# A change to a kernel

A Trainium2 kernel in Tile. Each change is traced through the code before it is run; then its result is given, and at the end why.

## The inputs

From the reference program:

~~~python
D_MODEL = 1024
BATCH = 1
SEQ = 512
DEPTH = 2
GRID_W = 64
Q_BLOCK = 128
ROPE_THETA = 10000.0
EPS = 1e-6
GQA_HEADS = 8
GQA_KV_HEADS = 2
GQA_GROUP = GQA_HEADS // GQA_KV_HEADS
GQA_HEAD_DIM = 64
GQA_WIDTH = GQA_HEADS * GQA_HEAD_DIM
GQA_KV_WIDTH = GQA_KV_HEADS * GQA_HEAD_DIM
MLA_HEADS = 8
MLA_Q_RANK = 256
MLA_KV_RANK = 128
MLA_NOPE_DIM = 64
MLA_ROPE_DIM = 32
MLA_V_DIM = 64
MLA_QK_DIM = MLA_NOPE_DIM + MLA_ROPE_DIM
MLA_WIDTH = MLA_HEADS * MLA_V_DIM
MIX_WIDTH = GQA_WIDTH + MLA_WIDTH
IN_SIZES = (GQA_WIDTH, GQA_KV_WIDTH, GQA_KV_WIDTH, MLA_Q_RANK, MLA_KV_RANK + MLA_ROPE_DIM)
IN_WIDTH = sum(IN_SIZES)
IN_OFFSETS = tuple(int(v) for v in np.cumsum(IN_SIZES)[:-1])
MEM_TOKENS = 256
MEM_HEADS = 4
MEM_HEAD_DIM = 128
MEM_WIDTH = MEM_HEADS * MEM_HEAD_DIM
N_EXPERTS = 16
EXPERT_FF = 512
EC_CAPACITY_FACTOR = 2
kernel_name = "hybrid_gqa_mla_memxattn_ecmoe_encoder"
_drawn_inputs = setup_inputs
def setup_inputs(seed: int = 0) -> dict:
    key = jax.random.key(seed)
    ks = iter(jax.random.split(key, 32))
    L = DEPTH
    def w(shape, fan_in):
        return jax.random.normal(next(ks), shape, jnp.float32) * fan_in ** -0.5
    def gain(shape):
        return 1.0 + 0.02 * jax.random.normal(next(ks), shape, jnp.float32)
    return {
        "x": jax.random.normal(next(ks), (BATCH, SEQ, D_MODEL), jnp.float32),
        "mem": jax.random.normal(next(ks), (BATCH, MEM_TOKENS, D_MODEL), jnp.float32),
        "ln_mix": gain((L, D_MODEL)),
        "w_in": w((L, D_MODEL, IN_WIDTH), D_MODEL),
        "gqa_q_norm": gain((L, GQA_HEAD_DIM)),
        "gqa_k_norm": gain((L, GQA_HEAD_DIM)),
        "mla_q_norm": gain((L, MLA_Q_RANK)),
        "mla_kv_norm": gain((L, MLA_KV_RANK)),
        "w_q_b": w((L, MLA_Q_RANK, MLA_HEADS * MLA_QK_DIM), MLA_Q_RANK),
        "w_kv_b": w((L, MLA_KV_RANK, MLA_HEADS * (MLA_NOPE_DIM + MLA_V_DIM)), MLA_KV_RANK),
        "out_norm_gqa": gain((L, GQA_WIDTH)),
        "out_norm_mla": gain((L, MLA_WIDTH)),
        "w_o": w((L, MIX_WIDTH, D_MODEL), MIX_WIDTH),
        "ln_mem": gain((L, D_MODEL)),
        "ln_mem_kv": gain((L, D_MODEL)),
        "w_mem_q": w((L, D_MODEL, MEM_WIDTH), D_MODEL),
        "w_mem_kv": w((L, D_MODEL, 2 * MEM_WIDTH), D_MODEL),
        "w_mem_o": w((L, MEM_WIDTH, D_MODEL), MEM_WIDTH),
        "ln_ffn": gain((L, D_MODEL)),
        "w_router": w((L, D_MODEL, N_EXPERTS), D_MODEL),
        "w_gate": w((L, N_EXPERTS, D_MODEL, EXPERT_FF), D_MODEL),
        "w_up": w((L, N_EXPERTS, D_MODEL, EXPERT_FF), D_MODEL),
        "w_down": w((L, N_EXPERTS, EXPERT_FF, D_MODEL), EXPERT_FF),
        "ln_final": gain((D_MODEL,)),
    }
def setup_inputs(seed=0):
    import zlib
    import numpy as np
    out = dict(_drawn_inputs(seed))
    spreads = {}
    factors = {'gqa_q_norm': 4.102,
     'gqa_k_norm': 3.811,
     'mla_q_norm': 3.646,
     'out_norm_gqa': 3.047,
     'out_norm_mla': 3.247,
     'ln_mem': 8.0,
     'ln_mem_kv': 8.0,
     'ln_ffn': 3.802,
     'ln_final': 2.922}
    for name, (base, spread) in spreads.items():
        noise = np.random.default_rng([zlib.crc32(name.encode()), seed]).standard_normal(out[name].shape)
        drawn = base * np.exp(spread * noise) if base else spread * noise
        out[name] = __import__('jax').numpy.asarray(drawn.astype(out[name].dtype))
    for name, factor in factors.items():
        out[name] = (out[name] * factor).astype(out[name].dtype)
    return out
~~~

## The kernel

This version passes the check below. Parts that the changes do not touch are left out, as marked.

~~~python
from contextlib import ExitStack
import numpy as np
import concourse.bass as bass
import concourse.tile as tile
from concourse import mybir
from concourse._compat import with_exitstack
F32 = mybir.dt.float32
F32R = mybir.dt.float32r
AF = mybir.ActivationFunctionType
ALU = mybir.AluOpType
AX = mybir.AxisListType
PSUM = bass.MemoryType.PSUM
P = 128
D = 1024
S = 512
L = 2
NB = S // P
ND = D // P
EPS = 1e-6
NE = 16
CAP = 64
FF = 512
EW_KEEP = 2
EW_A = 21
EW_B = (1, 8, 9, 0, 2, 3, 4, 5, 6, 10, 11, 12, 7)
NK0 = 1
V0 = 3
AFTER = 11
WARM_FROM = (8, 0)
WARM = 2
WARM_F = 15
XA = (2, 4)
MT = 6
MEM_EARLY = [0, 0, 2, 2]
OUT_EARLY = 3
KEEP_A = 2
KEEP_B = 1
RT = 3
MN = 7
MS = 10
FL_A = 1
P_BUFS = 5
B4 = 11
LA = 4
FO_SPLIT = 4
W_PRIO = 20
PT_M, PT_U, PT_N = 4, (1,), 64
POOL_M, POOL_U, POOL_N = 2, (1,), 64
EVAC_A = [(0, 1), (0, 3), (1, 1), (1, 3)]
EVAC = [(0, 1), (0, 3), (1, 1), (1, 3)]
EARLY = [(2, 2), (3, 0), (3, 2)]
@with_exitstack
def kernel_body(ctx: ExitStack, tc: tile.TileContext, a: dict, out: bass.AP):
    nc = tc.nc
    const = ctx.enter_context(tc.tile_pool(name="const", bufs=1))
    ew = ctx.enter_context(tc.tile_pool(name="ew", bufs=EW_KEEP))
    kt = ctx.enter_context(tc.tile_pool(name="kt", bufs=2))
    ps = ctx.enter_context(tc.tile_pool(name="ps", bufs=8, space=PSUM))
    hbm = ctx.enter_context(tc.tile_pool(name="hbm", bufs=1, space=bass.MemoryType.DRAM))
    uid = [0]
    def nm(s):
        uid[0] += 1
        return f"{s}_{uid[0]}"
    def bank():
        return ps.tile([P, 512], F32, tag="ps", name=nm("ps"))
    x = const.tile([P, NB, D], F32, name="x")
    ident = const.tile([P, P], F32, name="ident")
    nc.scalar.dma_start(ident, a["ident"])
    gains = const.tile([P, L, 43], F32, name="gains")
    nc.scalar.dma_start(gains, a["gains"])
    xd = a["x"].rearrange("(b p) d -> p b d", p=P)
    def load_x(i):
        nc.sync.dma_start(x[:, :, i * 256:i * 256 + 256], xd[:, :, i * 256:i * 256 + 256])
    mhalf = const.tile([P, 16], F32, name="mhalf")
    nc.gpsimd.memset(mhalf, -0.5)
    ones = const.tile([P, 1], F32, name="ones")
    nc.gpsimd.memset(ones, 1.0)
    iota = const.tile([P, S], F32, name="iota")
    fold = const.tile([P, NE], F32, name="fold")
    def late_constants():
        nc.sync.dma_start(iota, a["iota"])
        nc.sync.dma_start(fold, a["fold"])
    G_MIX, G_MEM, G_MKV, G_FFN, G_CQ, G_CKV, G_OG, G_OM = 0, 8, 16, 24, 32, 34, 35, 39
    def gain(l, base, i):
        return gains[:, l, base + i:base + i + 1]
    def rstd(pool, ss, n, width, tag="rs", eps=EPS):
        v = pool.tile([P, n], F32, tag=tag + "v", name=nm("var"), bufs=2)
        nc.vector.tensor_scalar(v, ss, 1.0 / width, eps, op0=ALU.mult, op1=ALU.add)
        r = pool.tile([P, n], F32, tag=tag, name=nm("rstd"), bufs=2)
        nc.gpsimd.tensor_tensor(out=r, in0=v, in1=mhalf[:, :n], op=ALU.pow)
        return r
    def split(dst_hi, dst_lo, src, scale=1.0):
        if isinstance(scale, float) and scale == 1.0:
            i = nc.scalar.copy(dst_hi, src)
            nc.vector.tensor_tensor(out=dst_lo, in0=src, in1=dst_hi.bitcast(F32), op=ALU.subtract)
        else:
            i = nc.scalar.activation(dst_hi, src, AF.Copy, scale=scale)
            nc.vector.scalar_tensor_tensor(out=dst_lo, in0=src, scalar=scale, in1=dst_hi.bitcast(F32),
                                           op0=ALU.mult, op1=ALU.subtract)
        return i
    class Weights:
        def __init__(self, pool, chunks):
            self.pool, self.chunks, self.made, self.dma, self.i = pool, chunks, [], [], 0
        def make(self, ahead):
            while len(self.made) < min(self.i + ahead, len(self.chunks)):
                src, nk, n = self.chunks[len(self.made)]
                raw = self.pool.tile([P, 2, 512], F32, tag="raw", name=nm("raw"), bufs=3)
                hi = self.pool.tile([P, 2, 512], F32R, tag="whi", name=nm("whi"), bufs=2)
                lo = self.pool.tile([P, 2, 512], F32R, tag="wlo", name=nm("wlo"), bufs=2)
                self.dma.append(nc.sync.dma_start(raw[:, :nk, :n], src))
                with tc.high_priority(offset=W_PRIO):
                    split(hi[:, :nk, :n], lo[:, :nk, :n], raw[:, :nk, :n])
                self.made.append((hi, lo))
        def get(self):
            self.make(2)
            self.i += 1
            return self.made[self.i - 1]
    def mm3(o, lh, ll, rh, rl, start, stop):
        nc.tensor.matmul(o, lh, rh, start=start, stop=False)
        nc.tensor.matmul(o, ll, rh, start=False, stop=False)
        nc.tensor.matmul(o, lh, rl, start=False, stop=stop)
    def square_sum(pool, junk, ss, src, n, scale=1.0):
        j = pool.tile([P, 512], mybir.dt.bfloat16, tag="junk", name=nm("junk"), bufs=1) if junk is None else junk
        nc.scalar.activation(j[:, :n], src, AF.Square, scale=scale, accum_out=ss)
    class Norm:
        def __init__(self, src):
            self.src = src
            self.ss = const.tile([P, NB, 2], F32, tag="nss", name=nm("nss"), bufs=3)
            self.v = const.tile([P, NB], F32, tag="nv", name=nm("nv"), bufs=3)
            self.r = const.tile([P, NB], F32, tag="nr", name=nm("nr"), bufs=3)
        def half(self, b, n, pool, junk=None):
            square_sum(pool, junk, self.ss[:, b, n:n + 1], self.src(b)[:, n * 512:(n + 1) * 512], 512)
        def rstd(self, b):
            ss, v = self.ss[:, b, :], self.v[:, b:b + 1]
            nc.vector.tensor_scalar(v, ss[:, 0:1], 1.0 / D, EPS, op0=ALU.mult, op1=ALU.add)
            nc.vector.scalar_tensor_tensor(out=v, in0=ss[:, 1:2], scalar=1.0 / D, in1=v, op0=ALU.mult, op1=ALU.add)
            self.last = nc.gpsimd.tensor_tensor(out=self.r[:, b:b + 1], in0=v, in1=mhalf[:, :1], op=ALU.pow)
            return self.r[:, b:b + 1]
        def apply(self, b, dst):
            nc.vector.tensor_scalar(dst, self.src(b), self.rstd(b), None, op0=ALU.mult)
    def x_norm():
        return Norm(lambda b: x[:, b, :])
    def softmax_exp(pool, s, n, groups=1, scale=None):
        m = pool.tile([P, groups], F32, tag="smm", name=nm("smm"), bufs=6)
        nc.vector.tensor_reduce(out=m, in_=s.rearrange("p (g n) -> p g n", g=groups), axis=AX.X, op=ALU.max, negate=True)
        if scale is not None:
            nc.vector.tensor_scalar(m, m, scale, None, op0=ALU.mult)
        p = pool.tile([P, 512], F32, tag="P", name=nm("P"), bufs=P_BUFS)
        z = pool.tile([P, groups], F32, tag="smz", name=nm("smz"), bufs=6)
        for g in range(groups):
            nc.scalar.activation(p[:, g * n:(g + 1) * n], s[:, g * n:(g + 1) * n], AF.Exp,
                                 bias=m[:, g:g + 1], scale=1.0 if scale is None else scale,
                                 accum_out=z[:, g:g + 1])
        return p, z
    def softmax_div(pool, p, z, n, groups=1, pool_engine=False):
        rz = pool.tile([P, groups], F32, tag="smr", name=nm("smr"), bufs=6)
        nc.vector.reciprocal(out=rz, in_=z)
        if pool_engine:
            nc.gpsimd.tensor_tensor(out=p, in0=p, in1=rz.broadcast_to([P, n]), op=ALU.mult)
            return
        for g in range(groups):
            pg = p[:, g * n:(g + 1) * n]
            nc.vector.tensor_scalar(pg, pg, rz[:, g:g + 1], None, op0=ALU.mult)
    ahead = {}
    ks2 = [[2 * i, 2 * i + 1] for i in range(4)]
    for l in range(L):
        core_s, mix_s = ExitStack(), ExitStack()
        cp = core_s.enter_context(tc.tile_pool(name=f"core{l}", bufs=1, reuse_waits="tile"))
        ap = mix_s.enter_context(tc.tile_pool(name=f"mix{l}", bufs=1, reuse_waits="tile"))
        def b4(shape, dt, n):
            return cp.tile(shape, dt, tag="b4", name=nm(n), bufs=B4)
# ... lines 172 to 180 left out
        W = Weights(cp, chunks)
        def gemm_tok(his, los, ks, n, post=()):
            acc = [bank() for _ in range(NB)]
            nk = sum(len(k) for k in ks)
            for ci, kk in enumerate(ks):
                wh, wl = W.get()
                for b in range(NB):
                    bs = slice(b * P, (b + 1) * P)
                    for j, k in enumerate(kk):
                        mm3(acc[b][:, :n], his[k][:, bs], los[k][:, bs], wh[:, j, :n], wl[:, j, :n], k == 0, k == nk - 1)
                    if (ci, b) in post:
                        post[ci, b]()
            return acc
        def transposed(xn, nblk, base, kper, also=None, lazy=False):
            his, los = [], []
            def more():
                th = b4([P, kper, nblk * P], F32R, "hTh")
                tl = b4([P, kper, nblk * P], F32R, "hTl")
                for i in range(kper):
                    d = len(his)
                    pt = bank()
                    for b in range(nblk):
                        nc.tensor.transpose(pt[:, b * P:(b + 1) * P], xn(b)[:, d * P:(d + 1) * P], ident)
                    split(th[:, i, :], tl[:, i, :], pt[:, :nblk * P], gain(l, base, d))
                    if also is not None:
                        also(d, pt[:, :nblk * P])
                    his.append(th[:, i, :])
# ... lines 208 to 213 left out
        def x_transposed(base, lazy=False):
            return transposed(lambda b: x[:, b, :], NB, base, 2, lazy=lazy)
# ... lines 216 to 225 left out
        mix_norm, ev = x_norm(), ap.tile([P, NB], F32, tag="ev", name=nm("ev"))
        def mix_rstd():
            for b in range(NB):
                for n in range(2):
                    mix_norm.half(b, n, cp)
                mix_norm.rstd(b)
            nc.vector.tensor_scalar(ev, mix_norm.v, EPS, None, op0=ALU.mult)
        tabs = {}
        qkg = ap.tile([P, 128], F32, tag="qkg", name=nm("qkg"))
        rope_m = ap.tile([P, 2, NB, 32], F32, tag="rope_m", name=nm("rope_m"))
        def rope_tables():
# ... lines 237 to 240 left out
            rope_g = ap.tile([P, 2, NB, 64], F32, tag="rope", name=nm("rope_g"))
            nc.sync.dma_start(rope_g, a["rope_g"])
            for nme, goff, sc in (("q", 0, 0.125), ("k", 64, 1.0)):
                g1 = ap.tile([P, 64], F32, tag="g1" + nme, name=nm("g1"))
                nc.gpsimd.tensor_scalar(g1, qkg[:, goff:goff + 64], sc, None, op0=ALU.mult)
                tcos = ap.tile([P, NB, 64], F32, tag="tc" + nme, name=nm("tc"))
                tsin = ap.tile([P, NB, 64], F32, tag="ts" + nme, name=nm("ts"))
# ... lines 248 to 255 left out
        qk = ap.tile([P, NB, 768], F32, tag="u12", name=nm("qk"))
        vg = ap.tile([P, NB, 128], F32, tag="vg", name=nm("vg"))
        cq = ap.tile([P, NB, 416], F32, tag="cq", name=nm("cq"))
        def rope_heads(pt, b, dst, nh, tab):
            w = nh * 64
            pt = pt[:, :w]
            j = ap.tile([P, 384], F32, tag="rsq", name=nm("rsq"))
            nc.scalar.square(j[:, :w], pt)
            ss = ap.tile([P, 8], F32, tag="rss", name=nm("rss"), bufs=2)
# ... lines 265 to 269 left out
            t1 = ap.tile([P, 384], F32, tag="rt1", name=nm("rt1"), bufs=RT)
            t1v = t1[:, :w].rearrange("p (h d) -> p h d", d=64)
            nc.vector.tensor_tensor(out=t1v, in0=pv, in1=tcos[:, b:b + 1, :].broadcast_to([P, nh, 64]), op=ALU.mult)
            t2 = ap.tile([P, 384], F32, tag="rt2", name=nm("rt2"), bufs=2)
# ... lines 274 to 280 left out
            def scale():
                for d in dst:
                    nc.vector.tensor_tensor(out=d, in0=t1v, in1=r.unsqueeze(2).broadcast_to([P, nh, 64]), op=ALU.mult)
            late.append(scale)
        late = []
        def flush(keep):
            while len(late) > keep:
                late.pop(0)()
        def q_cols(b, h0, nh):
            return [qk[:, b, h0 * 64:(h0 + nh) * 64].rearrange("p (h d) -> p h d", d=64)]
# ... lines 291 to 293 left out
        def evac_a(b):
            kc = qk[:, b, 512:768].rearrange("p (h r d) -> p h r d", h=2, r=2)
            rope_heads(acc_a[b][:, 0:128], b, [kc[:, :, r, :] for r in range(2)], 2, tabs["k"])
            rope_heads(acc_a[b][:, 256:384], b, q_cols(b, 0, 2), 2, tabs["q"])
            flush(KEEP_A)
            nc.scalar.activation(vg[:, b, :], acc_a[b][:, 128:256], AF.Copy, scale=mix_norm.r[:, b:b + 1])
# ... lines 300 to 304 left out
        def evac_b(b):
            rope_heads(acc_b[b], b, q_cols(b, 2, 6), 6, tabs["q"])
            flush(KEEP_B if b < NB - 1 else 0)
        class Unit:
            pass
        def stage_a(u):
            u.p, u.z = softmax_exp(cp, u.pair.score(u.r, u.qb), S)
        def stage_a2(u):
            softmax_div(cp, u.p, u.z, S, pool_engine=u.i % POOL_M in POOL_U and u.i < POOL_N)
        def stage_b(u):
            if u.w % 4 == 0:
                u.pair.pt = [b4([P, NB, 256], F32, "PT") for _ in range(2)]
            u.pt = u.pair.pt
            pt = bank()
            for tb in range(NB):
                nc.tensor.transpose(pt[:, tb * P:(tb + 1) * P], u.p[:, tb * P:(tb + 1) * P], ident)
            qs = slice(u.qb % 2 * P, u.qb % 2 * P + P)
            copy = nc.vector.tensor_copy if u.i % PT_M in PT_U and u.i < PT_N else nc.scalar.copy
            copy(u.pt[u.r][:, :, qs], pt.rearrange("p (t q) -> p t q", t=NB))
        def stage_c(u):
# ... lines 325 to 330 left out
            for tb in range(NB):
                for r in range(2):
                    nc.tensor.matmul(o[r * 64:r * 64 + 64, qs], u.pair.v(r, tb), u.pt[r][:, tb, :],
                                     start=tb == 0, stop=tb == NB - 1)
            if u.w == 7:
                u.pair.grp.add(o)
        class Group:
            def __init__(self, gbase, norm=None):
                self.gbase, self.norm, self.h, self.l, self.sq = gbase, norm, [], [], None
            def add(self, o):
                t = b4([P, 2, S], F32R, "oT")
                split(t[:, 0, :], t[:, 1, :], o, gain(l, self.gbase, len(self.h)))
                self.h.append(t[:, 0, :])
                self.l.append(t[:, 1, :])
                s2 = ap.tile([P, S], F32, tag="osq", name=nm("osq"), bufs=2)
                nc.scalar.square(s2, o)
                if self.sq is None:
                    self.sq = s2
                else:
                    nc.gpsimd.tensor_tensor(out=self.sq, in0=self.sq, in1=s2, op=ALU.add)
            def block(self, n, b):
# ... lines 352 to 355 left out
                for k in range(4):
                    wh, wl = self.w[k // 2]
                    mm3(acc, self.h[k][:, bs], self.l[k][:, bs], wh[:, k % 2, :], wl[:, k % 2, :], k == 0, k == 3)
                if n == 0 and b == 0:
                    pss = bank()
                    for i in range(NB):
                        nc.tensor.matmul(pss[:, i:i + 1], self.sq[:, i * P:(i + 1) * P], ones[:, 0:1], start=True,
                                         stop=True)
                    self.r = rstd(cp, pss[:, 0:NB], NB, 512, tag="ro")
                xs = x[:, b, n * 512:(n + 1) * 512]
                nc.vector.scalar_tensor_tensor(out=xs, in0=acc, scalar=self.r[:, b:b + 1], in1=xs,
                                               op0=ALU.mult, op1=ALU.add)
                if self.norm is not None:
                    self.norm.half(b, n, cp)
            def pieces(self):
                return [lambda n=n, b=b: self.block(n, b) for n in range(2) for b in range(NB)]
# ... lines 372 to 378 left out
        def prep_kk():
            kk = ap.tile([P, 2, 2, S], F32R, tag="k8", name=nm("kk"), bufs=2)
            st["kk"] = kk
            for h in range(2):
                pk = bank()
                for b in range(NB):
                    nc.tensor.transpose(pk[:, b * P:(b + 1) * P], qk[:, b, 512 + h * P:512 + h * P + P], ident)
                split(kk[:, h, 0, :], kk[:, h, 1, :], pk)
        def prep_q(hp):
            pq = bank()
            for b in range(NB):
                nc.tensor.transpose(pq[:, b * P:(b + 1) * P], qk[:, b, hp * P:(hp + 1) * P], ident)
            t = ap.tile([P, 2, S], F32R, tag="qm4", name=nm("qs"), bufs=4)
            for r in range(2):
                split(t[r * 64:r * 64 + 64, r, :], t[64 - r * 64:128 - r * 64, r, :], pq[r * 64:r * 64 + 64, :])
            st["q", hp] = t
        def pair_g(hp):
            pr = Pair()
            t, kk, kvh = st["q", hp], st["kk"], hp // 2
            def score(r, qb):
                s = bank()
                for i in range(2):
                    nc.tensor.matmul(s, t[:, r, qb * P:(qb + 1) * P], kk[:, kvh, i, :], start=i == 0, stop=i == 1)
                return s
            pr.score, pr.v, pr.grp = score, (lambda r, tb: vg[:, tb, kvh * 64:kvh * 64 + 64]), grp_g
            return pr
        def kr_rows():
            km = ap.tile([P, 2, 2, S], F32R, tag="k8", name=nm("km"), bufs=2)
            pt = bank()
            for b in range(NB):
                nc.tensor.transpose(pt[:96, b * P:(b + 1) * P], cq[:, b, 320:416], ident)
            for i in range(2):
                split(km[64:96, i, 0, :], km[64:96, i, 1, :], pt[64:96, :])
            st.setdefault("km", []).append(km)
        def mla_t():
            st["cqh"], st["cql"] = [], []
            for d in range(2):
                pt = bank()
                for b in range(NB):
                    nc.tensor.transpose(pt[:, b * P:(b + 1) * P], cq[:, b, d * P:(d + 1) * P], ident)
                t = b4([P, 2, S], F32R, "cqT")
                split(t[:, 0, :], t[:, 1, :], pt, gain(l, G_CQ, d))
# ... lines 421 to 424 left out
            for b in range(NB):
                nc.tensor.transpose(pt[:, b * P:(b + 1) * P], cq[:, b, 256:384], ident)
            split(ckvT[:, 0, :], ckvT[:, 1, :], pt, gain(l, G_CKV, 0))
            st["ckvT"] = ckvT
        def mla_q(g, b):
            if g == 0 and b == 0:
                st["qm"] = ap.tile([P, NB, 8, 96], F32, tag="u12", name=nm("qm"))
# ... lines 432 to 443 left out
            t1 = ap.tile([P, 4, 32], F32, tag="mt1", name=nm("mt1"), bufs=2)
            t2 = ap.tile([P, 4, 32], F32, tag="mt2", name=nm("mt2"), bufs=2)
# ... lines 446 to 451 left out
        def mla_kv_load():
            st["kvraw"] = b4([P, 2, 512], F32, "kvraw")
            nc.sync.dma_start(st["kvraw"], a["w_kv_b"][l])
        def mla_kv():
            wkh = b4([P, 2, 512], F32R, "wk")
            wvh = b4([P, 2, 512], F32R, "wv")
            raw = st["kvraw"]
            split(wkh[:, 0, :], wkh[:, 1, :], raw[:, 0, :])
            split(wvh[:, 0, :], wvh[:, 1, :], raw[:, 1, :])
            st["wkh"], st["wvh"] = wkh, wvh
            st["vm"] = ap.tile([P, NB, 512], F32, tag="vm", name=nm("vm"))
        def mla_v(b):
            acc = bank()
            bs = slice(b * P, (b + 1) * P)
            ckvT, wvh, vm = st["ckvT"], st["wvh"], st["vm"]
            mm3(acc, ckvT[:, 0, bs], ckvT[:, 1, bs], wvh[:, 0, :], wvh[:, 1, :], True, True)
            nc.scalar.copy(vm[:, b, :], acc)
        def prep_mk(hp):
            km, wkh, ckvT = st["km"][hp % 2], st["wkh"], st["ckvT"]
            pk = bank()
            hs = slice(hp * P, hp * P + P)
            mm3(pk, wkh[:, 0, hs], wkh[:, 1, hs], ckvT[:, 0, :], ckvT[:, 1, :], True, True)
            for i in range(2):
                split(km[0:64, i, 0, :], km[0:64, i, 1, :], pk[i * 64:i * 64 + 64, :])
        def prep_mq(h):
            qm = st["qm"]
            pq = bank()
            for b in range(NB):
                nc.tensor.transpose(pq[:96, b * P:(b + 1) * P], qm[:, b, h, :], ident)
            t = ap.tile([P, 2, S], F32R, tag="qm4", name=nm("qmT"), bufs=4)
            split(t[:96, 0, :], t[:96, 1, :], pq[:96, :], msc)
            st["qm", h] = t
        def pair_m(hp):
            pr = Pair()
            ts = [st["qm", 2 * hp + r] for r in range(2)]
            km, vm = st["km"][hp % 2], st["vm"]
            def score(r, qb):
                s = bank()
                bs = slice(qb * P, (qb + 1) * P)
                mm3(s, ts[r][:96, 0, bs], ts[r][:96, 1, bs], km[:96, r, 0, :], km[:96, r, 1, :], True, True)
                return s
            pr.score, pr.grp = score, grp_m
            pr.v = lambda r, tb: vm[:, tb, (2 * hp + r) * 64:(2 * hp + r) * 64 + 64]
            return pr
        hooks = {}
        def at(i, f):
            hooks.setdefault(i, []).append(f)
# ... lines 499 to 517 left out
        def mem_prelude():
            mn = [b4([P, D], F32, "mn") for _ in range(2)]
            norm = Norm(lambda b: mn[b])
            for b in range(2):
                nc.sync.dma_start(mn[b], a["mem"][:, b, :])
            for b in range(2):
                for n in range(2):
                    norm.half(b, n, cp)
                norm.apply(b, mn[b])
            mem_in["n"] = mn
        class Stream:
            def __init__(self, makers, hooks):
                self.makers, self.hooks, self.units, self.t = makers, hooks, [], 0
                self.n = 8 * len(makers)
# ... lines 532 to 550 left out
            def finish(self):
                last = max(self.n + LA, max(self.hooks))
                while self.t <= last:
                    self.step()
# ... lines 555 to 560 left out
        css = ap.tile([P, 2, NB], F32, tag="css", name=nm("css"))
# ... lines 562 to 564 left out
        def mla_sums(b):
            for i, sl in enumerate((slice(0, 256), slice(256, 384))):
                j = ap.tile([P, 256], F32, tag="cjunk", name=nm("cjunk"))
                c = cq[:, b, sl]
                nc.vector.scalar_tensor_tensor(out=j[:, :c.shape[-1]], in0=c, scalar=1.0, in1=c, op0=ALU.mult,
                                               op1=ALU.mult, accum_out=css[:, i, b:b + 1])
        def mla_norm():
            st["rq"] = rstd(ap, css[:, 0, :], NB, 256, tag="rcq")
            st["rkv"] = rstd(ap, css[:, 1, :], NB, 128, tag="rckv")
            kt1 = ap.tile([P, NB, 32], F32, tag="kt1", name=nm("kt1"))
            kt2 = ap.tile([P, NB, 32], F32, tag="kt2", name=nm("kt2"))
            kr = cq[:, :, 384:416]
            nc.gpsimd.tensor_tensor(out=kt1, in0=kr, in1=rope_m[:, 0], op=ALU.mult)
            nc.gpsimd.tensor_tensor(out=kt2[:, :, 0:16], in0=kr[:, :, 16:32], in1=rope_m[:, 1, :, 0:16], op=ALU.mult)
            nc.gpsimd.tensor_tensor(out=kt2[:, :, 16:32], in0=kr[:, :, 0:16], in1=rope_m[:, 1, :, 16:32], op=ALU.mult)
            nc.gpsimd.tensor_tensor(out=kr, in0=kt1, in1=kt2, op=ALU.add)
        def mla_scale(b):
            nc.vector.tensor_scalar(cq[:, b, 256:384], cq[:, b, 256:384], st["rkv"][:, b:b + 1], None, op0=ALU.mult)
# ... lines 583 to 594 left out
        ewa = moe.enter_context(tc.tile_pool(name=f"ewa{l}", bufs=EW_A, side="right", reuse_waits="tile"))
        def ring_tile():
            return ewa.tile([P, 1024], F32, tag="ew", name=nm("ew"), bufs=EW_A)
# ... lines 598 to 601 left out
            def next_gain(d, pt):
                nc.scalar.activation(mt[d // 4][:, d % 4, :], pt, AF.Copy, scale=gain(l + 1, G_MKV, d))
# ... lines 604 to 637 left out
        def out_part(n, b, ks):
            if n not in wo:
                wo[n] = [W.get() for _ in range(2)]
            if (n, b) not in early:
                early[n, b] = bank()
            acc = early[n, b]
            bs = slice(b * P, (b + 1) * P)
            for k in ks:
                wh, wl = wo[n][k // 2]
                mm3(acc, oh[k][:, bs], ol[k][:, bs], wh[:, k % 2, :], wl[:, k % 2, :], k == 0, k == 3)
            return acc
        def mem_step(i):
            if i < len(units):
# ... lines 651 to 653 left out
                for r in range(2):
                    nc.tensor.matmul(s[:, r * 256:r * 256 + 256], qT[2 * hp + r][:, bs], kT[:, 2 * hp + r, :],
                                     start=True, stop=True)
                probs[i] = softmax_exp(cp, s, 256, groups=2, scale=mem_norm.r[:, qb:qb + 1])
# ... lines 658 to 668 left out
            for j in range(4):
                nc.tensor.transpose(pt[:, j * P:(j + 1) * P], p[:, j * P:(j + 1) * P], ident)
            nc.scalar.copy(pts[0][:, :, bs], pt[:, 0:256].rearrange("p (m q) -> p m q", m=2))
            nc.vector.tensor_copy(pts[1][:, :, bs], pt[:, 256:512].rearrange("p (m q) -> p m q", m=2))
            if qb == NB - 1:
# ... lines 674 to 676 left out
                for r in range(2):
                    o = bank()
                    for m in range(2):
                        nc.tensor.matmul(o, vv[:, m, (2 * hp + r) * P:(2 * hp + r + 1) * P], pts[r][:, m, :],
                                         start=m == 0, stop=m == 1)
                    t = b4([P, 2, S], F32R, "oTm")
# ... lines 683 to 709 left out
        def next_keys(ks):
            if ks[0] == 0:
                t = kt.tile([P, 1024], F32, tag="kt", name=nm("kT"), bufs=2)
# ... lines 713 to 715 left out
            for k in ks:
                for h in range(4):
                    nc.tensor.matmul(acc[h][:, :256], wmk[k // 2][:, k % 2, h * P:(h + 1) * P], mt[k // 4][:, k % 4, :],
                                     start=k == 0, stop=k == ND - 1)
            if ks[-1] == ND - 1:
                for h in range(4):
                    nc.scalar.copy(ahead["kT"][:, h, :], acc[h][:, :256])
        def next_values(steps):
            for i in steps:
                if i == 0:
                    ahead["vacc"] = [bank() for _ in range(2)]
                k, m = i // 2, i % 2
                nc.tensor.matmul(ahead["vacc"][m], mt[k // 4][:, k % 4, m * P:(m + 1) * P], wmv[k // 2][:, k % 2, :],
                                 start=k == 0, stop=k == ND - 1)
        def next_values_out():
            t = kt.tile([P, 1024], F32, tag="kt", name=nm("vv"), bufs=2)
            ahead["vv"] = t.rearrange("p (m n) -> p m n", m=2)
            for m in range(2):
                nc.scalar.copy(ahead["vv"][:, m, :], ahead["vacc"][m])
        ffn_norm = x_norm()
        wr = cp.tile([P, ND, NE], F32, tag="wr", name=nm("wr"))
        nc.sync.dma_start(wr, a["wr"][:, l])
        wrg = cp.tile([P, ND, 32], F32, tag="wrg", name=nm("wrg"))
# ... lines 739 to 742 left out
        lgt = cp.tile([P, NB, P], F32, tag="P", name=nm("lgt"), bufs=P_BUFS)
        aff = const.tile([P, NB, 32], F32, tag="aff", name=nm("aff"))
        nc.gpsimd.memset(aff[:, :, NE:32], 0.0)
        xrows = hbm.tile([S, D], F32, name=f"xrows{l}")
        def out_block(n, b):
            acc = out_part(n, b, (2, 3) if (n, b) in early else range(4))
            xs = x[:, b, n * 512:(n + 1) * 512]
            nc.vector.tensor_tensor(out=xs, in0=acc, in1=xs, op=ALU.add)
            ffn_norm.half(b, n, cp)
            if n == 1:
                ffn_norm.rstd(b)
        ht = {}
        def features(n, b):
            if n == 0:
                ht[b] = b4([P, ND, P], F32, "rht")
            pt = bank()
            for i in range(4):
                d = n * 4 + i
                nc.tensor.transpose(pt[:, i * P:(i + 1) * P], x[:, b, d * P:(d + 1) * P], ident)
            src = pt.rearrange("p (d t) -> p d t", d=4)
            nc.scalar.copy(ht[b][:, n * 4:n * 4 + 2, :], src[:, 0:2])
            nc.vector.tensor_copy(ht[b][:, n * 4 + 2:n * 4 + 4, :], src[:, 2:4])
        def logits(n, b):
            if n == 0:
                plg[b] = bank()
            for j in range(4):
                d = n * 4 + j
                nc.tensor.matmul(plg[b][32 * j:32 * j + 32, 0:P], wrg[:, d, :], ht[b][:, d, :], start=n == 0, stop=n == 1)
            if n == 1:
                nc.scalar.copy(lgt[:, b, :], plg[b][:, 0:P])
        def scaled(b):
            nc.tensor.matmul(plg[b][:, P:P + NE], lgt[:, b, :], fold, start=True, stop=True)
        def affinity(b):
            lg, r = plg[b][:, P:P + NE], ffn_norm.r[:, b:b + 1]
            m = cp.tile([P, 1], F32, tag="am", name=nm("am"), bufs=2)
            nc.vector.tensor_reduce(out=m, in_=lg, axis=AX.X, op=ALU.max, negate=True)
            nc.vector.tensor_scalar(m, m, r, None, op0=ALU.mult)
            z = cp.tile([P, 1], F32, tag="az", name=nm("az"), bufs=2)
            plg["e"] = nc.scalar.activation(aff[:, b, 0:NE], lg, AF.Exp, bias=m, scale=r, accum_out=z)
            rz = cp.tile([P, 1], F32, tag="ar", name=nm("ar"), bufs=2)
            nc.vector.reciprocal(out=rz, in_=z)
            nc.vector.tensor_scalar(aff[:, b, 0:NE], aff[:, b, 0:NE], rz, None, op0=ALU.mult)
        def turned(b):
            if b == 0:
                plg["T"] = bank()
            h, c = 32 * (b // 2), b % 2 * P
            nc.tensor.matmul(plg["T"][h:h + 32, c:c + P], aff[:, b, :], ident, start=True, stop=True)
        def rows_out(b):
            for n in range(2):
                t = cp.tile([P, 512], F32, tag="P", name=nm("xn"), bufs=P_BUFS)
                ns = slice(n * 512, n * 512 + 512)
                with tc.issue_after(plg["e"].ins):
                    nc.scalar.activation(t, x[:, b, ns], AF.Copy, scale=ffn_norm.r[:, b:b + 1])
                with tc.issue_after(ffn_norm.last.ins):
                    nc.gpsimd.dma_start(xrows[b * P:(b + 1) * P, ns], t)
        order = [(n, b) for n in range(2) for b in range(NB)]
        for i in range(len(order) + 3):
            if i < len(order):
                out_block(*order[i])
            if 0 <= i - 1 < len(order):
                features(*order[i - 1])
            if 0 <= i - 2 < len(order):
                logits(*order[i - 2])
            if 0 <= i - 3 - NB < NB:
                scaled(i - 3 - NB)
                affinity(i - 3 - NB)
            if i - 4 >= NB:
                turned(i - 4 - NB)
        if l < L - 1:
            next_keys(range(NK0))
        turned(NB - 1)
        for b in range(NB):
            rows_out(b)
        pT = plg["T"]
        core_s.close()
        ewb = [moe.enter_context(tc.tile_pool(name=f"ewb{l}_{n}", bufs=1, reuse_waits="tile")) for n in range(len(EW_B))]
        mp = moe.enter_context(tc.tile_pool(name=f"moe{l}", bufs=1, reuse_waits="tile"))
        tk = mp.tile([64, 1024], F32, tag="xg", name=nm("tk"), bufs=3)
        wk, m8 = tk[:, 0:256], tk[:, 256:256 + CAP]
        at8 = mp.tile([64, CAP], mybir.dt.uint32, name=nm("at8"))
        tok = mp.tile([P, NE // 2], F32, name=nm("tok"))
        gate = mp.tile([P, NE // 2], F32, name=nm("gate"))
        row = mp.tile([P, NE // 2], mybir.dt.int32, name=nm("row"))
        if l < L - 1:
            next_keys(range(NK0, ND))
        idle = bank()
        def warm(behind, n):
            nc.tensor.matmul(idle[:8, 0:P], behind, ident[:behind.shape[0], :], start=True, stop=True)
            for _ in range(n):
                nc.tensor.matmul(idle[:, 0:256], x[:, 0, 0:P], x[:, 0, 0:256], start=True, stop=True)
        for i in range(CAP // 8):
            src, best = wk if i else pT[0:64, 0:256], m8[:, 8 * i:8 * i + 8]
            nc.vector.max(out=best, in_=src)
            nc.vector.max_index(out=at8[:, 8 * i:8 * i + 8], in_max=best, in_values=src)
            if i < CAP // 8 - 1:
                nc.vector.match_replace(out=wk, in_to_replace=best, in_values=src, imm_value=-1.0)
            if WARM_FROM[l] <= i < CAP // 8 - 1:
                warm(best, WARM)
        c = [tk[0:NE, 320 + CAP * i:320 + CAP * i + CAP] for i in range(5)]
        m2, t1, t2, dt, later = c
        nc.scalar.copy(m2, m8[32:32 + NE, ::-1])
        nc.vector.tensor_copy(t1, at8[0:NE, :])
        nc.vector.tensor_scalar(t2, at8[32:32 + NE, ::-1], float(S // 2), None, op0=ALU.add)
        nc.vector.tensor_tensor(out=later, in0=m2, in1=m8[0:NE, :], op=ALU.is_gt)
        nc.vector.tensor_tensor(out=dt, in0=t2, in1=t1, op=ALU.subtract)
        nc.vector.tensor_tensor(out=dt, in0=dt, in1=later, op=ALU.mult)
        nc.vector.tensor_tensor(out=t1, in0=t1, in1=dt, op=ALU.add)
        nc.vector.tensor_tensor(out=m2, in0=m2, in1=m8[0:NE, :], op=ALU.max)
        if l < L - 1:
            next_values(range(V0))
        pk = bank()
        for j, src in enumerate((t1, m2)):
            for i in range(2):
                placed = nc.tensor.matmul(pk[i * 64:i * 64 + 64, j * 8:j * 8 + 8], src, ident[0:NE, i:NE:2],
                                          start=True, stop=True)
        nc.vector.tensor_copy(row, pk[:, 0:8])
        nc.scalar.copy(tok, pk[:, 0:8])
        nc.scalar.copy(gate, pk[:, 8:16])
        use, prev = [], None
        for p in range(NE // 2 + 1):
            def pair(q, cs):
                use.extend((2 * q + i, c) for c in cs for i in range(2))
            if p < NE // 2:
                pair(p, range(4))
            if prev is not None:
                pair(prev, range(8, 12))
            if p < NE // 2:
                pair(p, range(4, 8))
            prev = p
        pre = 10 if l < L - 1 else 0
        ring = [(ew, "ew", EW_KEEP)] * EW_KEEP + [(ewa, "ew", EW_A)] * (EW_A - pre) + [(kt, "kt", 2)] * (2 if l > 0 else 0)
        early = len(ring)
        ring += [(ewb[n], "ew", 1) for n in EW_B]
        ring += [(ewa, "ew", EW_A)] * pre
        once = {len(ring): (mp, "y", 2), len(ring) + 1: (mp, "y", 2)}
        where, order = {}, []
        for u in range(len(ring) + len(once)):
            if u not in once:
                where[u] = ring[len(order)]
                order.append(u)
        loaded, used, fetched = {}, [0], []
        def load(u, slot):
            src = a["moe"][l, use[u][0], use[u][1]]
            if len(slot) == 2:
                parts = [pool.tile([P, 512], F32, tag=tag, name=nm("ew"), bufs=bufs) for pool, tag, bufs in slot]
                for i in range(2):
                    nc.sync.dma_start(parts[i], src[:, i * 512:i * 512 + 512])
            else:
                pool, tag, bufs = slot
                t = pool.tile([P, 1024], F32, tag=tag, name=nm("ew"), bufs=bufs)
                fetched.append(nc.sync.dma_start(t, src))
                parts = [t[:, i * 512:i * 512 + 512] for i in range(2)]
            loaded[u] = parts
        with tc.issue_after(W.dma[AFTER].ins):
            for u in order[:early]:
                load(u, where[u])
        for u in sorted([*once, *order[early:]]):
            with tc.issue_after(fetched[-1].ins):
                load(u, once[u] if u in once else where[u])
        def chunk(e, c):
            u = used[0]
            used[0] += 1
            assert use[u] == (e, c)
            if u not in loaded:
                load(u, ring[(u - len(ring) - len(once)) % len(ring)])
            return loaded.pop(u)
        class Experts:
            pass
        prs = [Experts() for _ in range(NE // 2)]
        for p, e in enumerate(prs):
            e.p = p
        def features_of(e, n):
            if n == 0:
                e.xg = mp.tile([P, ND, P], F32, tag="xg", name=nm("xg"), bufs=3)
            pt = bank()
            for i in range(4):
                d = n * 4 + i
                nc.tensor.transpose(pt[:, i * P:(i + 1) * P], e.rows[:, d * P:(d + 1) * P], ident)
            for i in range(4):
                d = n * 4 + i
                if e.p == 0 and i % 2:
                    nc.vector.tensor_scalar(e.xg[:, d, :], pt[:, i * P:(i + 1) * P], gain(l, G_FFN, d), None, op0=ALU.mult)
                else:
                    nc.scalar.activation(e.xg[:, d, :], pt[:, i * P:(i + 1) * P], AF.Copy, scale=gain(l, G_FFN, d))
        def selection(e):
            e.sel = mp.tile([P, S], F32R, tag="sel", name=nm("sel"), bufs=2)
            nc.vector.tensor_scalar(e.sel, iota, tok[:, e.p:e.p + 1], None, op0=ALU.is_equal)
        def fetch(e):
            e.rows = mp.tile([P, D], F32, tag="rows", name=nm("rows"), bufs=2)
            nc.gpsimd.indirect_dma_start(out=e.rows, out_offset=None, in_=xrows,
                                         in_offset=bass.IndirectOffsetOnAxis(ap=row[:, e.p:e.p + 1], axis=0))
        turn = [placed]
        def in_turn(*args, **kw):
            with tc.issue_after(turn[0].ins):
                turn[0] = nc.tensor.matmul(*args, **kw)
        def up_half(e, acc, w, kc):
            for j in range(4):
                k = kc * 4 + j
                if j % 2 == 0:
                    ch = [chunk(2 * e.p + i, w * 4 + k // 2) for i in range(2)]
                for i in range(2):
                    in_turn(acc[i * 64:i * 64 + 64, :], e.xg[:, k, i * 64:i * 64 + 64],
                            ch[i][j % 2], start=k == 0, stop=k == 7)
        def hid_t(e):
            pH = bank()
            for f in range(4):
                nc.tensor.transpose(pH[:, f * P:(f + 1) * P], e.hid[:, f * P:(f + 1) * P], ident)
            e.y = []
            e.hT = mp.tile([P, 4, P], F32, tag="sg", name=nm("hT"), bufs=1)
            nc.scalar.copy(e.hT, pH.rearrange("p (f s) -> p f s", f=4))
        def down(e, n, parts=(0, 1)):
            if parts[0] == 0:
                e.py = bank()
            for c in parts:
                ch = [chunk(2 * e.p + i, 8 + 2 * n + c) for i in range(2)]
                for j in range(2):
                    f = 2 * c + j
                    for i in range(2):
                        in_turn(e.py[i * 64:i * 64 + 64, :], e.hT[:, f, i * 64:i * 64 + 64], ch[i][j],
                                start=f == 0, stop=f == 3)
            if parts[-1] == 1:
                t = mp.tile([P, 2, 512], F32R, tag="y", name=nm("y"), bufs=2)
                e.last = split(t[:, 0, :], t[:, 1, :], e.py)
                e.y.append((t[:, 0, :], t[:, 1, :]))
        def scatter(e, n):
            last = l == L - 1 and e.p == NE // 2 - 1
            for b in range(NB):
                ns = slice(n * 512, n * 512 + 512)
                o = bank()
                sl = e.sel[:, b * P:(b + 1) * P]
                for i in range(2):
                    nc.tensor.matmul(o, sl, e.y[n][i], start=i == 0, stop=i == 1)
                nc.vector.tensor_tensor(out=x[:, b, ns], in0=o, in1=x[:, b, ns], op=ALU.add)
                if last and n == 0:
                    if b == 0:
                        e.out = []
                    pool, tag, bufs = ring[(len(use) + b - len(ring) - len(once)) % len(ring)]
                    e.out.append(pool.tile([P, D], F32, tag=tag, name=nm("ew"), bufs=bufs))
                    nc.gpsimd.tensor_tensor(out=e.out[b][:, ns], in0=x[:, b, ns], in1=lnf[:, ns], op=ALU.mult)
                elif last:
                    half(b, 1)
                    last_norm.rstd(b)
                    final(b, e.out[b])
        def half(b, n):
            last_norm.half(b, n, mp, mp.tile([P, 1024], F32, tag="xg", name=nm("junk"), bufs=3))
        def final(b, o):
            r = last_norm.r[:, b:b + 1]
            nc.scalar.activation(o[:, 0:512], o[:, 0:512], AF.Copy, scale=r)
            nc.vector.scalar_tensor_tensor(out=o[:, 512:1024], in0=x[:, b, 512:1024], scalar=r, in1=lnf[:, 512:1024],
                                           op0=ALU.mult, op1=ALU.mult)
            if FO_SPLIT > b:
                nc.sync.dma_start(out[b * P:(b + 1) * P, :], o)
            else:
                for n in range(2):
                    nc.sync.dma_start(out[b * P:(b + 1) * P, n * 512:n * 512 + 512], o[:, n * 512:n * 512 + 512])
        last_norm = x_norm()
        prev = None
        for e in prs[:2]:
            fetch(e)
        if l < L - 1:
            with tc.issue_after(placed.ins):
                next_values(range(V0, 2 * ND))
        else:
            warm(tok, WARM_F)
        for n in range(2):
            features_of(prs[0], n)
        if l < L - 1:
            next_values_out()
        for e in prs:
            end = e.p == NE // 2 - 1
            ag = bank()
            up_half(e, ag, 0, 0)
            if prev is not None:
                hid_t(prev)
            if not end:
                features_of(prs[e.p + 1], 0)
            up_half(e, ag, 0, 1)
            if prev is not None:
                for n in range(2):
                    down(prev, n)
            au = bank()
            up_half(e, au, 1, 0)
            if not end:
                features_of(prs[e.p + 1], 1)
                if e.p + 2 < NE // 2:
                    fetch(prs[e.p + 2])
            if prev is not None and not end:
                for n in range(2):
                    scatter(prev, n)
            if not end:
                selection(e)
            up_half(e, au, 1, 1)
            if end:
                scatter(prev, 0)
            sg = mp.tile([P, FF], F32, tag="sg", name=nm("sg"), bufs=1)
            nc.scalar.activation(sg, ag, AF.Silu)
            nc.vector.scalar_tensor_tensor(out=sg, in0=au, scalar=gate[:, e.p:e.p + 1], in1=sg, op0=ALU.mult,
                                           op1=ALU.mult)
            e.hid = sg
            before, prev = prev, e
        hid_t(e)
        scatter(before, 1)
        selection(e)
        if l == L - 1:
            lnf = mp.tile([P, D], F32, tag="rows", name=nm("lnf"), bufs=2)
            nc.scalar.dma_start(lnf, a["lnf"])
        down(e, 0)
        down(e, 1, (0,))
        scatter(e, 0)
        down(e, 1, (1,))
        if l == L - 1:
            with tc.issue_after(e.last.ins):
                for b in range(NB):
                    half(b, 0)
        scatter(e, 1)
        moe.close()
def _rope_tables(rot):
    axis = rot // 2
    row = np.repeat(np.arange(S // 64, dtype=np.float32), 64)
    col = np.tile(np.arange(64, dtype=np.float32), S // 64)
    inv = np.float32(10000.0) ** (-np.arange(0, axis, 2, dtype=np.float32) / np.float32(axis))
    ang = np.concatenate([row[:, None] * inv[None, :], col[:, None] * inv[None, :]], axis=-1).astype(np.float32)
    c, s = np.cos(ang), np.sin(ang)
    t = np.stack([np.concatenate([c, c], -1), np.concatenate([-s, s], -1)])
    return np.ascontiguousarray(t.reshape(2, NB, P, rot).transpose(2, 0, 1, 3)).astype(np.float32)
def _layout(i):
    def kchunk(w, nk):
        l, k, n = w.shape
        return np.ascontiguousarray(w.reshape(l, k // (P * nk), nk, P, n).transpose(0, 1, 3, 2, 4))
    def cols(g):
        return g.reshape(L, -1, P)
    a = {}
    a["x"] = np.ascontiguousarray(i["x"].reshape(S, D))
    a["mem"] = np.ascontiguousarray(i["mem"].reshape(2, P, D).transpose(1, 0, 2))
    g = np.concatenate([cols(i[n]) for n in ("ln_mix", "ln_mem", "ln_mem_kv", "ln_ffn", "mla_q_norm", "mla_kv_norm",
                                             "out_norm_gqa", "out_norm_mla")], axis=1)
    a["gains"] = np.ascontiguousarray(g.transpose(2, 0, 1))
    qk = np.concatenate([i["gqa_q_norm"], i["gqa_k_norm"]], axis=1)
    a["qkg"] = np.ascontiguousarray(np.broadcast_to(qk[None], (P, L, 128)))
    a["lnf"] = np.ascontiguousarray(np.broadcast_to(i["ln_final"][None], (P, D)))
    a["wr"] = np.ascontiguousarray(i["w_router"].reshape(L, ND, P, NE).transpose(2, 0, 1, 3))
    a["rope_g"] = _rope_tables(64)
    a["rope_m"] = _rope_tables(32)
    a["iota"] = np.ascontiguousarray(np.broadcast_to(np.arange(S, dtype=np.float32)[None], (P, S)))
    a["ident"] = np.eye(P, dtype=np.float32)
    a["fold"] = np.tile(np.eye(32, NE, dtype=np.float32), (4, 1))
    w = i["w_in"]
    a["w_in_a"] = kchunk(np.concatenate([w[:, :, 512:768], w[:, :, 0:128]], axis=2), 2)
    a["w_in_b"] = kchunk(w[:, :, 128:512], 2)
    a["w_in_c"] = kchunk(w[:, :, 768:1184], 2)
    a["w_q_b"] = np.concatenate([kchunk(i["w_q_b"][:, :, g * 384:g * 384 + 384], 2) for g in range(2)], axis=1)
    kv = i["w_kv_b"].reshape(L, P, 8, 2, 64)
    a["w_kv_b"] = np.ascontiguousarray(kv.transpose(0, 1, 3, 2, 4).reshape(L, P, 2, 512))
    wo = i["w_o"].reshape(L, 2, 2, 2, P, 2, 512)
    a["w_o"] = np.ascontiguousarray(wo.transpose(0, 1, 5, 2, 4, 3, 6))
    a["w_mem_q"] = kchunk(i["w_mem_q"], 2)
    a["w_mem_k"] = kchunk(i["w_mem_kv"][:, :, 0:512], 2)
    a["w_mem_v"] = kchunk(i["w_mem_kv"][:, :, 512:1024], 2)
    wm = i["w_mem_o"].reshape(L, 2, 2, P, 2, 512)
    a["w_mem_o"] = np.ascontiguousarray(wm.transpose(0, 4, 1, 3, 2, 5))
    moe = np.empty((L, NE, 12, P, 1024), np.float32)
    for n, name in enumerate(("w_gate", "w_up")):
        m = i[name].reshape(L, NE, 4, 2, P, FF).transpose(0, 1, 2, 4, 3, 5)
        moe[:, :, 4 * n:4 * n + 4] = m.reshape(L, NE, 4, P, 1024)
    m = i["w_down"].reshape(L, NE, 2, 2, P, 2, 512).transpose(0, 1, 5, 2, 4, 3, 6)
    moe[:, :, 8:12] = m.reshape(L, NE, 4, P, 1024)
    a["moe"] = moe
    return a
def kernel(**inputs):
    import concourse.bacc as bacc
    from concourse.bass_utils import run_bass_kernel_spmd
    arrays = _layout({k: np.asarray(v) for k, v in inputs.items()})
    nc = bacc.Bacc("TRN2", target_bir_lowering=False, num_devices=1)
    aps = {k: nc.dram_tensor(k, v.shape, mybir.dt.from_np(v.dtype), kind="ExternalInput").ap()
           for k, v in arrays.items()}
    out = nc.dram_tensor("out", (S, D), F32, kind="ExternalOutput").ap()
    with tile.TileContext(nc) as tc:
        kernel_body(tc, aps, out)
    r = run_bass_kernel_spmd(nc, [arrays], core_ids=[0])
    return r.results[0]["out"].reshape(1, S, D)
~~~

## The check

Each version is built for the chip and then run in the instruction-level simulator with its race detector on. The run must end, and the outputs must be finite and agree with the reference within bounds. A version can fail by a data race, a semaphore race, a deadlock, NaN or inf, wrong values, a read of memory that it has not written, or a refusal by the build. The simulator fills memory that was never written with NaN and refuses most reads of bytes that still belong to an earlier tile. Tile gives a tile its slot at its first write; tiles of one tag take their slots in the order in which the code first writes them, while other ready work may be reordered; a deadlock over slots is found when the kernel is built.

## Change 1, to the kernel above

~~~diff
--- before.py
+++ after.py
@@ -911,13 +911,18 @@
         prs = [Experts() for _ in range(NE // 2)]
         for p, e in enumerate(prs):
             e.p = p
+        turn = [placed]
+        def in_turn(*args, **kw):
+            with tc.issue_after(turn[0].ins):
+                turn[0] = nc.tensor.matmul(*args, **kw)
         def features_of(e, n):
             if n == 0:
                 e.xg = mp.tile([P, ND, P], F32, tag="xg", name=nm("xg"), bufs=3)
             pt = bank()
             for i in range(4):
                 d = n * 4 + i
-                nc.tensor.transpose(pt[:, i * P:(i + 1) * P], e.rows[:, d * P:(d + 1) * P], ident)
+                with tc.issue_after(turn[0].ins):
+                    turn[0] = nc.tensor.transpose(pt[:, i * P:(i + 1) * P], e.rows[:, d * P:(d + 1) * P], ident)
             for i in range(4):
                 d = n * 4 + i
                 if e.p == 0 and i % 2:
@@ -931,10 +936,6 @@
             e.rows = mp.tile([P, D], F32, tag="rows", name=nm("rows"), bufs=2)
             nc.gpsimd.indirect_dma_start(out=e.rows, out_offset=None, in_=xrows,
                                          in_offset=bass.IndirectOffsetOnAxis(ap=row[:, e.p:e.p + 1], axis=0))
-        turn = [placed]
-        def in_turn(*args, **kw):
-            with tc.issue_after(turn[0].ins):
-                turn[0] = nc.tensor.matmul(*args, **kw)
         def up_half(e, acc, w, kc):
             for j in range(4):
                 k = kc * 4 + j
@@ -946,7 +947,8 @@
         def hid_t(e):
             pH = bank()
             for f in range(4):
-                nc.tensor.transpose(pH[:, f * P:(f + 1) * P], e.hid[:, f * P:(f + 1) * P], ident)
+                with tc.issue_after(turn[0].ins):
+                    turn[0] = nc.tensor.transpose(pH[:, f * P:(f + 1) * P], e.hid[:, f * P:(f + 1) * P], ident)
             e.y = []
             e.hT = mp.tile([P, 4, P], F32, tag="sg", name=nm("hT"), bufs=1)
             nc.scalar.copy(e.hT, pH.rearrange("p (f s) -> p f s", f=4))
@@ -971,7 +973,7 @@
                 o = bank()
                 sl = e.sel[:, b * P:(b + 1) * P]
                 for i in range(2):
-                    nc.tensor.matmul(o, sl, e.y[n][i], start=i == 0, stop=i == 1)
+                    in_turn(o, sl, e.y[n][i], start=i == 0, stop=i == 1)
                 nc.vector.tensor_tensor(out=x[:, b, ns], in0=o, in1=x[:, b, ns], op=ALU.add)
                 if last and n == 0:
                     if b == 0:
~~~

### Trace

1. The diff, hunk by hunk.
- Hunk 1: `turn = [placed]` and `in_turn` are defined before `features_of`. The four transposes of `features_of` into `pt` (tag "ps") join the TensorE chain. They read `e.rows` (tag "rows", 2 slots).
- Hunk 2: the old definitions of `turn` and `in_turn` are removed.
- Hunk 3: the four `hid_t` transposes into `pH` join the chain. They read `e.hid` (tag "sg", `bufs=1`).
- Hunk 4: the `scatter` matmuls into `o` go through `in_turn`. They read `e.sel` (tag "sel") and `e.y` (tag "y", 2 slots).

2. Names and operands. `placed` is bound in the `pk` loop, above the new definition. The operands, shapes and `start`/`stop` flags are unchanged and no tile is added. `turn[0].ins` is now also taken from the return value of a transpose; the Trainium skill does not say what the builder returns there. Its page "TensorE: Matmul & The Clock Gate" calls a transpose a matmul in transpose mode, and `.ins` is already taken from matmul, activation and DMA returns. This is a small risk only.

3. Direction of the edges. Each edge points to the previously traced chain member, so data edges and chain edges both follow program order. They cannot form a cycle alone. A cycle needs a tile whose slot is freed only by an instruction later in the chain than that tile's consumer.

4. Tag "sg", one slot. Is there a cycle through this slot? `sg` of pair p is written by `nc.scalar.activation(sg, ag, AF.Silu)` at the end of trip p. In trip p+1, `hid_t(prev)` reads it, and then `nc.scalar.copy(e.hT, ...)` takes the slot. `down(prev, n)` reads `hT`, and after it `sg` of pair p+1 is written. The use sequence is sg0, hT0, sg1, hT1, up to sg7, hT7. Every release comes before the next first write in program order, which closes the question.

5. Tags "xg" (3 slots) and "rows" (2 slots).
- `tk` is released by the `pk` matmuls, ahead of the chain.
- xg of pair p+1 is written in trip p while xg p is live, so two of three slots are held.
- `fetch(prs[e.p + 2])` follows `features_of(prs[e.p + 1], 1)`. Rows p+2 need the slot of rows p, last read in trip p-1 (before the loop for p=0).
- `lnf` comes after both remaining rows tiles are read, so a slot is free.

6. Tag "y", two slots. `len(ring)` is 2+11+13+10=36 for l=0 and 2+21+2+13=38 for l=1. The `once` chunks are u=36,37 and u=38,39, each of shape [P,1024] in tag "y", and they are written before any `y` tile.
- The `use` order: p=0 gives u 0-15. p=1 gives gate u 16-23, down(0) u 24-31 and up u 32-39.
- So the `once` chunks belong to pair 1's up weights. `up_half(e, au, 1, 0)` uses u 32-35 and `up_half(e, au, 1, 1)` uses u 36-39.
- Both y slots are therefore held until `up_half(e, au, 1, 1)` of trip p=1 has read them.

7. Trip p=1 in program order.
- `down(prev, 0)` and `down(prev, 1)` run their matmuls. Each ends in `t = mp.tile([P, 2, 512], F32R, tag="y", ..., bufs=2)` and `split`, which need a y slot.
- Then come `up_half(e, au, 1, 0)` and `features_of(prs[2], 1)`.
- Then `scatter(prev, n)`, which reads `e.y[n][i]`.
- Last is `up_half(e, au, 1, 1)`.

Before the change the scatter matmuls were outside the chain. TensorE could run `up_half(e, au, 1, 1)` first and free the `once` slots, and the split and scatter followed.

8. The same trip after hunk 4, for l=0.
- The first scatter matmul waits for y(0,0), written by `split`.
- That write needs a y slot, held by the tiles of u=36 and u=37.
- Those tiles are read in `up_half(e, au, 1, 1)` at j=0,1 (k=4,5, chunk 4+4//2=6): `ch = [chunk(2 * e.p + i, w * 4 + k // 2) ...]`, giving (2,6) and (3,6), which are u=36,37.
- These matmuls are `in_turn`, and `turn[0]` is now the last scatter matmul.

The cycle is scatter, y split, y slot, release of u=36/37, up matmul, scatter. The loads of u=36,37 are traced first with tag "y", so the stated write order gives them the slots. For l=1, u=38,39 (chunk 7, j=2,3) form the same cycle.

9. PSUM, 8 banks. In trip 1 the long-held banks are `ag`, `au` and two `py`. The `pH`, `pt` and `o` banks are evacuated in program order, so bank pressure adds no separate cycle.

10. Weighing. Steps 4, 5 and 9 close. The `.ins` question of step 2 is only possible. The y-slot cycle of step 8 follows from printed lines, holds on every schedule and appears already in layer 0. The forecast is a deadlock over the "y" slots, found when the kernel is built.

Verdict before the run: it deadlocks (chance of passing: 4 in 100).

### Result

The version deadlocked.

~~~text
DeadlockException: Deadlock detected!
Tile sel_1115_4448 (needed by I-4449, InstTensorScalarPtr from kernel.py::934) is waiting for a slot of tag 'sel' of pool 'moe0' (bufs=2); all of that tag's slots are held by sel_1049_4154, sel_1071_4279.
Tile y_1057_4210 (needed by I-4211, InstTensorCopy from kernel.py::94) is waiting for a slot of tag 'y' of pool 'moe0' (bufs=2); all of that tag's slots are held by ew_1032_4055, ew_1033_4057.
Tile rows_1152_4585 (needed by I-4588, InstDMACopy from kernel.py::937) is waiting for a slot of tag 'rows' of pool 'moe0' (bufs=2); all of that tag's slots are held by rows_1062_4243, rows_1106_4412.
Tile ew_1137_4528 (needed by I-4529, InstDMACopy from kernel.py::893) is waiting for a slot of tag 'ew' of pool 'ew' (bufs=2); all of that tag's slots are held by ew_1072_4285, ew_1073_4287.
Tile ew_1141_4540 (needed by I-4541, InstDMACopy from kernel.py::893) is waiting for a slot of tag 'ew' of pool 'ewa0' (bufs=21); all of that tag's slots are held by ew_1076_4297, ew_1077_4299, ew_1078_4305, ew_1079_4307, ew_1084_4330, ew_1085_4332, ew_1086_4338, ew_1087_4340, ew_1089_4347, ew_1090_4349, ew_1091_4355, ew_1122_4470, ew_1123_4472, ew_1124_4478, ew_1125_4480, ew_1130_4503, ew_1131_4505, ew_1132_4511, ew_1133_4513, ew_1135_4520, ew_1136_4522.
Tile ew_1165_4633 (needed by I-4634, InstDMACopy from kernel.py::893) is waiting for a slot of tag 'ew' of pool 'ewb0_1' (bufs=1); all of that tag's slots are held by ew_1092_4357.
Tile ew_1168_4643 (needed by I-4644, InstDMACopy from kernel.py::893) is waiting for a slot of tag 'ew' of pool 'ewb0_8' (bufs=1); all of that tag's slots are held by ew_1095_4367.
Tile ew_1169_4645 (needed by I-4646, InstDMACopy from kernel.py::893) is waiting for a slot of tag 'ew' of pool 'ewb0_9' (bufs=1); all of that tag's slots are held by ew_1096_4369.
[cut]
~~~

## Trying a fix

Step 8 found this fault: `y_1057_4210` is the first `split` output, and the holders of both "y" slots, `ew_1032_4055` and `ew_1033_4057`, are u=36 and u=37. A repair must let `up_half(e, au, 1, 1)` precede the chained scatter; the message's tail is cut.

~~~diff
--- before.py
+++ after.py
@@ -1029,7 +1029,4 @@
                 if e.p + 2 < NE // 2:
                     fetch(prs[e.p + 2])
-            if prev is not None and not end:
-                for n in range(2):
-                    scatter(prev, n)
             if not end:
                 selection(e)
@@ -1037,4 +1034,7 @@
             if end:
                 scatter(prev, 0)
+            elif prev is not None:
+                for n in range(2):
+                    scatter(prev, n)
             sg = mp.tile([P, FF], F32, tag="sg", name=nm("sg"), bufs=1)
             nc.scalar.activation(sg, ag, AF.Silu)
~~~

The last up half now reads u=36 to 39 before any scatter joins the chain, so both "y" slots fall free in either layer. The two `py` banks wait longer, but with `ag`, `au` and one passing bank they make five of eight. `selection(e)` now precedes `scatter(prev, n)`; two "sel" slots hold both pairs, since the pair before was read a trip earlier. A hidden second cycle is the remaining, small risk. Chance of passing: 88 in 100.

The patched version passed the check.

The pass confirms that with every scatter behind the last up half, the slots free up in both layers and no second cycle shows; the patched version was not run on a chip. The patch cures the fault and keeps all hunks of the change. It gives up the scatter's place ahead of that up half in trips 2 to 6 too, where the "y" slots no longer hold `once` chunks and no move was needed. The "must" written before the run is too strong: by the code, keeping the `once` chunks out of tag "y" would also break this cycle, though no run shows it.

## Why change 1 failed

The rule comes from the code and the message: a tile waits until a holder of its tag is released, and `tc.issue_after(turn[0].ins)` fixes the TensorE order, so a holder's readers in the chain have to stand ahead of the waiting tile's consumer there. The 'sel', 'rows' and 'ew' waits likely follow from the stall on tag "y".

On a chip. The build stops while the instructions are being ordered, so no program exists and nothing reaches a chip.

The trace in hindsight. Steps 6 to 8 decided it; `len(ring)` of 36 and 38 and the chunks u=36,37 and u=38,39 recount correctly. Step 3 holds, with its tile read as the one that waits for the slot (`y`): the freeing instruction comes later in the chain than the consumer of `y`. The result settles the `.ins` doubt of step 2: the build accepted a transpose's return value and reached slot allocation. The layer 1 cycle of step 8 is not shown, since the printed message names 'moe0'; the patched version moves the scatter in both layers and so covers it too.

To carry over. When a change adds instructions to an `issue_after` chain, list each tag whose slots are lent to tiles written earlier (here weight chunks in tag "y"). Check that no reader of a lent slot is ordered, through the chain or otherwise, behind a consumer of the tile that waits for that slot.
